# A change to a kernel

A Trainium2 kernel in raw Bass. Each change is traced through the code before it is run; then its result is given, and at the end why.

## The inputs

From the reference program:

~~~python
D_MODEL = 1024
BATCH = 1
SEQ = 256
DEPTH = 1
RET_HEADS = 8
RET_DK = 64
RET_DV = 128
RET_CHUNK = 128
ROPE_BASE = 10000.0
SB_HEADS = 8
SB_DH = 64
SB_BLOCK = 128
PEER_HEADS = 8
N_KEYS = 128
N_EXPERTS = N_KEYS * N_KEYS
PEER_TOPK = 16
PEER_DKEY = 256
PEER_CHUNK = 128
EPS = 1e-6
RET_QK = RET_HEADS * RET_DK
RET_V = RET_HEADS * RET_DV
SB_W = SB_HEADS * SB_DH
IN_SIZES = (RET_QK, RET_QK, RET_V, RET_V, SB_W, SB_W, SB_W, D_MODEL, D_MODEL)
IN_WIDTH = sum(IN_SIZES)
DEPTH_2 = 2
CHUNK = 64
N_MIXERS = 2
N_A_LAYERS = (DEPTH_2 + 1) // 2
N_B_LAYERS = DEPTH_2 // 2
SGU_CHUNK = 2 * CHUNK
SGU_HALF = D_MODEL
SGU_GROUPS = 16
SGU_GROUP_DIM = SGU_HALF // SGU_GROUPS
RWKV_HEAD_DIM = 64
RWKV_HEADS = D_MODEL // RWKV_HEAD_DIM
DECAY_LORA = 64
AAA_LORA = 64
GATE_LORA = 160
GN_EPS = 64e-5
N_SHIFT_MIX = 6
FFN_DIM = 2816
CONV_WIDTH = 3
RMS_EPS = 1e-6
_drawn_inputs = setup_inputs
def setup_inputs(seed=0):
    out = dict(first_inputs(seed))
    for name, value in second_inputs(seed + 1).items():
        if name != "x":
            out[name + "_2"] = value
    return out
def setup_inputs(seed=0):
    import zlib
    import numpy as np
    out = dict(_drawn_inputs(seed))
    spreads = {}
    factors = {'ret_k_norm': 2.995,
     'ret_group_norm': 2.78,
     'sb_q_norm': 3.978,
     'sb_k_norm': 4.257,
     'sgu_b_in_2': 3.666,
     'sgu_g_v_2': 5.213,
     'rwkv_w1_2': 8.0,
     'rwkv_w2_2': 8.0,
     'rwkv_a0_2': 3.331,
     'rwkv_a1_2': 8.0,
     'rwkv_a2_2': 8.0,
     'rwkv_k_k_2': 3.266,
     'rwkv_ln_w_2': 3.01,
     'rwkv_ln_b_2': 7.784,
     'ffn_conv_b_2': 3.216}
    for name, (base, spread) in spreads.items():
        noise = np.random.default_rng([zlib.crc32(name.encode()), seed]).standard_normal(out[name].shape)
        drawn = base * np.exp(spread * noise) if base else spread * noise
        out[name] = __import__('jax').numpy.asarray(drawn.astype(out[name].dtype))
    for name, factor in factors.items():
        out[name] = (out[name] * factor).astype(out[name].dtype)
    return out
~~~

## The kernel

This version passes the check below. Parts that the changes do not touch are left out, as marked.

~~~python
import numpy as np
import concourse.bass as bass
from concourse import mybir
P = 128
D = 1024
KT = D // P
SEQ = 256
TC = SEQ // P
HEADS = 8
DK = 64
DV = 128
N_KEYS = 128
TOPK = 16
SLOTS = HEADS * TOPK
F = 2816
FBLOCKS = F // 256
# ... lines 17 to 34 left out
CONST_AT = {}
# ... lines 36 to 50 left out
UNIT_W = 2048
RAW_SLOTS = 5
HI_SLOTS = 3
# ... lines 54 to 62 left out
SPLIT_UNITS = [n for n in range(N_UNITS) if n not in WHOLE_UNITS]
# ... lines 64 to 68 left out
SLOT_OF = [n % RAW_SLOTS if n < UNIT_AT["LORA1"] else (n - UNIT_AT["LORA1"]) % RAW_SLOTS for n in range(N_UNITS)]
# ... lines 70 to 76 left out
        self.at = {}
        self.next = 0
        self.held = set()
    def hold(self, names):
        self.held = {self.at[n][0] for n in names}
    def take(self, name, fills=1):
        while self.next in self.held:
            self.next = (self.next + 1) % 8
        b = self.next
        self.next = (b + 1) % 8
        self.fills[b] += fills
        self.at[name] = (b, self.uses[b], self.fills[b])
# ... lines 89 to 101 left out
def build(nc, d_x, d_const, d_param, d_rows, d_ring, d_k12, d_u, d_v, d_up, d_down, d_brow, d_final, d_out, upto=99):
    plan = BankPlan()
    sems = {}
    def S(name):
        if name not in sems:
            sems[name] = nc.alloc_semaphore(name)
        return sems[name]
    base = (nc.sbuf_base + 31) // 32 * 32
    total = (nc.sbuf_base + nc.sbuf_bytes_remaining - base) // 4
    def view(name, at, shape, dt=F32):
        return nc.alloc_sbuf_tensor_at(name, [P] + list(shape), dt, offset=base + 4 * at)
    at = 0
# ... lines 114 to 129 left out
    XT_AT = at - KT * SEQ
# ... lines 131 to 135 left out
    RING_AT = at
    SLOT_W = 2 * UNIT_W
# ... lines 138 to 142 left out
    ARENA_AT = RING_AT + (RAW_SLOTS + HI_SLOTS) * UNIT_W
# ... lines 144 to 146 left out
    DECAY_AT = CONST_AT["decay"][0]
# ... lines 148 to 150 left out
    def col(name, j, n=1):
        a = PARAM_AT[name] + j
        return param[:, a:a + n]
# ... lines 154 to 168 left out
    x_hi = view("x_hi", XT_AT, [KT, SEQ], F32R)
# ... lines 170 to 204 left out
    assert RING_AT + HALF_TILES * SEQ == ARENA_AT and a <= U_AT
# ... lines 206 to 211 left out
    x_lo = view("x_lo", DECAY_AT, [KT, SEQ], F32R)
# ... lines 213 to 221 left out
    a_hi = [view(f"a_hi{i}", XT_AT + SEQ * i, [SEQ], F32R) for i in range(2)]
    a_hi_f = [t[:, :].bitcast(F32) for t in a_hi]
    a_lo = [view(f"a_lo{i}", XT_AT + 512 + SEQ * i, [SEQ], F32R) for i in range(2)]
# ... lines 225 to 228 left out
    uT = view("uT", ARENA_AT, [KT, SEQ])
    vv = view("vv", ARENA_AT + 2048, [TC, D])
    y_lo = view("y_lo", ARENA_AT + 4096, [KT, SEQ], F32R)
    y_hi = view("y_hi", ARENA_AT + 6144, [KT, SEQ], F32R)
    x_lo_sgu = view("x_lo_sgu", ARENA_AT + 10240, [KT, SEQ], F32R)
    sq_junk = view("sq_junk", ARENA_AT + 6144, [TC, D])
    ws = view("ws", ARENA_AT + 8192, [16, P])
    acc = view("acc", ARENA_AT, [2, 4, SEQ])
    gate = view("gate", ARENA_AT + 2048, [2, 2, SEQ])
# ... lines 238 to 244 stand in the diff
    assert first_slots == [[2, 3], [0, 1]]
    up_tensors = lambda name, dt: [[[view(f"{name}{l}{i}{v}", raw_at[up_slots[l][2 * i + v]], [KT, 256], dt) for v in range(2)] for i in range(2)] for l in range(2)]
    up_raw, up_lo = up_tensors("up_raw", F32), up_tensors("up_lo", F32R)
    up_hi = [[view(f"up_hi{i}{v}", ARENA_AT + 8192 + SLOT_W * i + HALF_UP * v, [KT, 256], F32R) for v in range(2)] for i in range(2)]
# ... lines 249 to 255 left out
    def unit(name, n, shape=(KT, SEQ), dt=F32):
        return view(name, ARENA_AT + 2048 * n, list(shape), dt)
# ... lines 258 to 272 left out
    clT = view("clT", DECAY_AT, [KT, SEQ])
    starts = view("starts", BROW_AT, [KT * SEQ])
    decT = clT
    incT = view("incT", XT_AT, [KT, SEQ])
# ... lines 277 to 281 left out
    MX_AT, SG_AT = ARENA_AT + 2048, ARENA_AT + 2048 * 9
# ... lines 283 to 318 left out
    PS = [nc.alloc_psum_tensor(f"bank{b}", [P, 512], F32) for b in range(8)]
# ... lines 320 to 336 left out
    def drain(name, ins):
        ins.then_inc(drained[plan.at[name][0]], 1)
# ... lines 339 to 347 left out
    def wait_x(eng, i, c, j):
        if i == 0:
            eng.wait_ge(S(f"x{c}_loaded"), 16)
        elif i % 2:
            wait_drained(eng, ({1: "wo", 3: "so", 5: "wo2"}[i], j, c))
# ... lines 353 to 371 left out
    with nc.Block() as block:
        @block.tensor
        def _(pe):
# ... lines 375 to 380 left out
            def full(name, ins):
                ins.then_inc(filled[plan.at[name][0]], 1)
# ... lines 383 to 385 left out
            def parts(n, kt):
                h = SPLIT_UNITS.index(n)
                hi, lo = (w[:, :].rearrange("p (k n) -> p k n", k=kt) for w in (hi_tile(h), unit_lo[SLOT_OF[n]]))
                return hi, lo, lambda: pe.wait_ge(S("unit_hi_ready"), h + 1), lambda: pe.wait_ge(S("unit_lo_ready"), h + 1)
# ... lines 390 to 406 left out
            def rows_first(name, n, x_hi_, x_lo_, i, groups):
                outs = [fill((name, 0, c)) for c in range(TC)]
                at_ = lambda x, k, c: x[:, k, c * P:(c + 1) * P]
                for g, group in enumerate(groups):
                    units = [parts(n + half, 4) for half in group]
                    for c in range(TC):
                        if c and g == 0 and i:
                            transposes_of_tokens(i, c)
                        for half, (hi, _, wait_hi, _) in zip(group, units):
# ... lines 416 to 423 left out
                    for half, (_, lo, _, wait_lo) in zip(group, units):
# ... lines 425 to 436 left out
            def rows(name, n, j, x_hi_, x_lo_, halves=2, arrived=None, tokens_last=False):
                outs = [fill((name, j, c)) for c in range(TC)]
                for half in range(halves):
                    hi, lo, wait_hi, wait_lo = parts(n + half, 4)
# ... lines 441 to 472 left out
            def cols(name, n, b, x_hi_, x_lo_, arrived=None):
                hi, lo, wait_hi, wait_lo = parts(n, KT)
# ... lines 475 to 489 left out
            def first_cols(name, n, x_hi_, x_lo_, i):
# ... lines 491 to 493 left out
                part = lambda b, m: outs[b][:, m * SEQ:(m + 1) * SEQ]
# ... lines 495 to 636 left out
            for b in range(8):
                used = plan.uses[b]
                pe.wait_ge(drained[b], used)
            def hidden(t, q, first):
# ... lines 641 to 644 left out
                hi, lo = (w.rearrange("p (k e) -> p k e", k=KT) for w in (rows_hi[q % 2][:, :], rows_lo[q][:, :]))
# ... lines 646 to 714 left out
            plan.next = 0
            transposes_of_tokens(2, 0)
            rows_first("sv", UNIT_AT["SV"], x_hi, x_lo_sgu, 2, ([0, 1],))
            pe.wait_ge(S("experts_added"), 4)
            rows("sv", UNIT_AT["SV"] + 2, 1, x_hi, x_lo_sgu)
            for b in range(4):
                cols("su", UNIT_AT["SU"] + b, b, x_hi, x_lo_sgu)
# ... lines 722 to 736 left out
            for j in range(2):
                rows("so", UNIT_AT["SOUT"] + 2 * j, j, y_hi, y_lo, arrived=None if j else y_arrived, tokens_last=j == 1)
            if upto < 6:
                return
            def cols_by_parts(name, n, b, x_hi_, x_lo_, hi_arrived, lo_arrived):
                hi, lo, wait_hi, wait_lo = parts(n, KT)
# ... lines 743 to 746 left out
                for k in range(KT):
                    hi_arrived(k)
                    for m in range(2):
                        mm(out_(m), tile(hi, k, m), x_hi_[:, k, :], start=k == 0 and m == 0, stop=False, skip_group_check=True)
                wait_lo()
                for k in range(KT):
                    for m in range(2):
                        mm(out_(m), tile(lo, k, m), x_hi_[:, k, :], start=False, stop=False, skip_group_check=True)
                for k in range(KT):
                    lo_arrived(k)
                    for m in range(2):
                        t = mm(out_(m), tile(hi, k, m), x_lo_[:, k, :], start=False, stop=k == KT - 1, skip_group_check=True)
# ... lines 759 to 765 stand in the diff
                for b in set(range(8)) - turned:
                    pe.wait_ge(drained[b], plan.uses[b])
# ... lines 768 to 808 stand in the diff
                    parts = [(h_hi, down_hi, None), (h_lo, down_hi, "h_lo_ready"), (h_hi, down_lo, "down_lo_ready")]
                    if last:
                        parts = [parts[0], parts[2], parts[1]]
                    places = [(c, b) for c in range(TC) for b in range(2)]
                    for open_ in [[p] for p in places] if last else [places]:
                        for part, (h, w, ready) in enumerate(parts):
                            if part:
                                pe.wait_ge(S(ready), n + (base_ + 1))
                            for m in range(2):
                                for c, b in open_:
                                    t = mm(PS[4 + 2 * c + b][:, :], h[s][:, m, c * P:(c + 1) * P], w[s][:, m, b * 512:(b + 1) * 512],
# ... lines 820 to 833 stand in the diff
            if upto < 7:
                return
            plan.next = 0
            transposes_of_norm(4)
            plan.hold([("xt", 4, b) for b in range(4)])
# ... lines 839 to 868 left out
            for b in range(4):
# ... lines 870 to 873 left out
                if b == 0:
# ... lines 875 to 879 left out
                    plan.hold([])
# ... lines 881 to 1056 left out
            def turned(th):
                pe.wait_ge(S("ys_ready"), 2 * th + 2)
                for b in range(2):
                    o = fill(("yt", th, b), 2)
                    ends = [None, None]
                    for j in range(4):
                        for half in range(2):
                            for par in range(2):
                                r = head(par)
                                at_ = j * P + half * RCH
                                ends[par] = mm(o[r, at_:at_ + RCH], ys[r, 2 * th + half, 4 * b + j, :], ident[r, r], start=True, stop=True)
                    full_by_heads(("yt", th, b), ends)
            def out_rows(j, c):
                o = fill(("wo2", j, c))
                for half in range(2):
                    n = UNIT_AT["WO"] + 2 * j + half
                    hi, lo, wait_hi, wait_lo = parts(n, 4)
# ... lines 1074 to 1076 left out
                    for k in range(4):
                        mm(o[:, :], tokens(yg_hi, k), hi[:, k, :], start=half == 0 and k == 0, stop=False)
                    wait_drained(pe, ("yt", c, half))
                    for k in range(4):
                        mm(o[:, :], tokens(yg_lo, k), hi[:, k, :], start=False, stop=False)
                    wait_lo()
                    for k in range(4):
                        t = mm(o[:, :], tokens(yg_hi, k), lo[:, k, :], start=False, stop=half == 1 and k == 3)
                    if half:
                        full(("wo2", j, c), t)
                    elif c == TC - 1:
                        t.then_inc(S("first_half_done"), 1)
                        halves_done[0] += 1
                        release[n] = (S("first_half_done"), halves_done[0])
                if c == TC - 1:
# ... lines 1092 to 1099 stand in the diff
        @block.sync
        def _(sp):
            def load(n, free=False):
                if BEFORE[n] is not None and not free:
                    wait_released(sp, BEFORE[n])
# ... lines 1105 to 1135 left out
            if upto >= 4:
# ... lines 1137 to 1146 left out
                for n in range(RAW_SLOTS):
# ... lines 1148 to 1150 left out
                    if upto >= 5:
                        sp.wait_ge(S("rows_used"), HALF_TILES)
                        load(UNIT_AT["SV"] + n, free=True)
                    v_rounds(rounds[n], rounds[n + 1])
            if upto >= 5:
                sp.wait_ge(S("rows_used"), N_KEYS)
                sp.dma_start(b_v[:, :], d_brow[:, 0:1024]).then_inc(S("b_v_loaded"), 16)
                sp.dma_start(b_s[:, :, :], d_brow[:, 2048:3072].rearrange("p (m t) -> p m t", m=8)).then_inc(S("b_s_loaded"), 16)
                sp.dma_start(ln_w[:, :, :], d_brow[:, 1024:1536].rearrange("p (m v) -> p m v", m=8)).then_inc(S("ln_loaded"), 16)
                sp.dma_start(ln_b[:, :, :], d_brow[:, 1536:2048].rearrange("p (m v) -> p m v", m=8)).then_inc(S("ln_loaded"), 16)
                for n in range(UNIT_AT["SV"] + RAW_SLOTS, UNIT_AT["LORA1"]):
# ... lines 1162 to 1171 stand in the diff
                        sp.wait_ge(S("down_done"), free)
                    sp.dma_start(whole(down_raw[s]), d_down[l][n].rearrange("p (m n) -> p m n", m=2)).then_inc(S(f"down{s}_loaded"), 16)
                before = UNIT_AT["WO" if l else "SOUT"]
                if l == 0:
                    wait_released(sp, UNIT_AT["WS"])
                up(0, 0, None, 0)
                wait_released(sp, before)
                up(0, 0, None, 1)
                for j in range(2):
                    wait_filled(sp, ("wo2" if l else "so", j, 1))
# ... lines 1182 to 1192 stand in the diff
                feed_loads(0)
# ... lines 1194 to 1202 stand in the diff
                for c in range(TC):
                    for j in range(2):
                        wait_drained(sp, ("v", j, c))
                sp.wait_ge(S("kk_ready"), 1)
                for c in range(NRC):
# ... lines 1208 to 1234 left out
        def _(act):
            A = nc.scalar.activation
            step = Steps(act, S("act_steps"))
            def norm_sums(i, before_last=None):
# ... lines 1239 to 1242 left out
                for n, (c, j) in enumerate(order):
# ... lines 1244 to 1247 left out
                    A(XN[:, c, w], X[:, c, w], ACT.Square, scale=1.0 / 32, accum_out=norm_ss(i, c, j)).then_inc(S("norm_ss"), 1)
                    if j:
                        act.wait_ge(S("norm_ss"), 4 * i + n + 1)
                        act.wait_ge(S("norm_ms"), 2 * i + c + 1)
                        A(norm_sd(i, c), norm_ss(i, c, 1), ACT.Sqrt, bias=norm_ss(i, c, 0)).then_inc(S("norm_sd"), 1)
            def hi_of(name, dst, gain=None):
                o = wait_filled(act, name)
                for m in range(2):
                    scale = 1.0 if gain is None else col(gain[0], gain[1] + m)
                    t = A(dst[:, m, :], o[:, m * SEQ:(m + 1) * SEQ], ACT.Copy, scale=scale)
                t.then_inc(S("turned_hi"), 1)
                hi_made[name] = len(hi_made) + 1
            def norm_split(i, gain, banks=range(4)):
                for b in banks:
                    o = wait_filled(act, ("xt", i, b))
                    for k, w, part in turned_parts(i, b, o):
                        t = A(x_hi[:, k, w], part, ACT.Copy, scale=col(gain, k))
                    t.then_inc(S("x_hi_ready"), 1)
            made = [0]
            def units_ahead(last):
                while made[0] <= last:
                    n = made[0]
                    made[0] += 1
                    if n in WHOLE_UNITS:
# ... lines 1272 to 1276 left out
                    A(hi_tile(h)[:, :], unit_raw[SLOT_OF[n]][:, :], ACT.Copy).then_inc(S("unit_hi_ready"), 1)
            def copy(name, dst):
                o = wait_filled(act, name)
                drain(name, A(dst, o[:, :], ACT.Copy))
# ... lines 1281 to 1286 left out
            for j in range(N_WIN):
# ... lines 1288 to 1304 left out
                if 8 <= j <= 11:
                    for h in (2 * j - 16, 2 * j - 15):
                        o = wait_filled(act, ("ry", h))
                        drain(("ry", h), A(Y[:, :, h * DV:(h + 1) * DV], o[:, 0:256].rearrange("p (c e) -> p c e", c=TC), ACT.Copy))
                if j == 10:
                    hi_of(("sb", 0), sb_hi[:, 0:2, :])
                if j in (8, 10):
                    act.wait_ge(S("minus_abs_ready"), (j - 6) // 2)
                    step(A(SP[:, :, :], SP[:, :, :], ACT.Exp))
                    A(SP[:, :, :], SP[:, :, :], ACT.Ln, bias=C("ones")[:, 0:1]).then_inc(S("ln_ready"), 1)
# ... lines 1315 to 1341 left out
            def hidden_gelu(t, q):
                act.wait_ge(S("hidden_filled"), t + 1)
                A(table[:, t, :], PS[q % 4][:, 0:SEQ], ACT.Gelu_apprx_tanh).then_inc(S("hidden_used"), 1)
            def hidden_gelu_in_bank(t, q):
                act.wait_ge(S("hidden_filled"), t + 1)
                A(PS[q % 4][:, 0:SEQ], PS[q % 4][:, 0:SEQ], ACT.Gelu_apprx_tanh).then_inc(S("gelu_ready"), 1)
            def hidden_round(i, first=False):
                for q in range(ROWS_RING):
# ... lines 1350 to 1354 left out
                    A(rows_hi[q % 2][:, :], rows_raw[q][:, :], ACT.Copy).then_inc(S("u_hi_ready"), 1)
# ... lines 1356 to 1365 left out
            def half_round(i, in_bank=ROWS_RING):
                for q in range(ROWS_RING):
# ... lines 1368 to 1370 left out
                    A(rows_hi[q % 2][:, :], rows_raw[q][:, :], ACT.Copy).then_inc(S("u_hi_ready"), 1)
# ... lines 1372 to 1379 left out
            def output_round(i, first=False):
                for q in range(ROWS_RING):
# ... lines 1382 to 1385 left out
                    A(rows_hi[q % 2][:, :], rows_raw[q][:, :], ACT.Copy).then_inc(S("v_hi_ready"), 1)
# ... lines 1387 to 1389 left out
                    A(a_hi[q % 2][:, :], table[:, t, :], ACT.Copy).then_inc(S("a_hi_ready"), 1)
# ... lines 1391 to 1413 left out
            for b in range(4):
                o = wait_filled(act, ("su", b))
                for m in range(2):
                    t = A(uT[:, 2 * b + m, :], o[:, m * SEQ:(m + 1) * SEQ], ACT.Gelu, bias=col("b_u", 2 * b + m))
                drain(("su", b), t)
            units_ahead(UNIT_AT["SOUT"])
            for b in range(4):
# ... lines 1421 to 1423 left out
                A(y_hi[:, 2 * b:2 * b + 2, :], PS[plan.at[("sp", b)][0]][:, :], ACT.Copy).then_inc(S("y_hi_ready"), 1)
# ... lines 1425 to 1428 left out
            def feed_forward(l):
                base_ = FBLOCKS * l
                at_ = PARAM_AT[f"conv{l}"]
                before = (16 * 6 * l, 16 * 5 * l)
                def hi_up(n, s, turn, half=None):
                    for v in range(2) if half is None else (half,):
                        act.wait_ge(S(f"up{s}{v}_loaded"), turn + (before[s] + 16))
                        A(whole(up_hi[s][v]), whole(up_raw[l][s][v]), ACT.Copy).then_inc(S(f"up_hi{v}_ready"), 1)
                def hi_down(n, s, turn):
# ... lines 1438 to 1451 stand in the diff
                hi_up(0, 0, 0, 0)
                norm_sums(3 + 2 * l, lambda: hi_up(0, 0, 0, 1))
                norm_split(3 + 2 * l, f"norm_ffn{l}")
                hi_up(1, 1, 0)
# ... lines 1456 to 1462 left out
                with act.Fori(1, FBLOCKS // 2 - 1) as i:
# ... lines 1464 to 1469 left out
                block_(FBLOCKS - 3, 0, False)
                hi_up(FBLOCKS - 1, 0, 16 * (FBLOCKS // 2))
                hi_down(FBLOCKS - 2, 1, 16 * (FBLOCKS // 2 - 1))
                block_(FBLOCKS - 2, 1, False)
                hi_down(FBLOCKS - 1, 0, 16 * (FBLOCKS // 2))
                block_(FBLOCKS - 1, 0, False)
# ... lines 1476 to 1478 left out
            act.wait_ge(S("down_done"), FBLOCKS - 1)
            units_ahead(UNIT_AT["K"])
            norm_sums(4)
            for b in range(4):
                o = wait_filled(act, ("xt", 4, b))
                A(XT[:, 2 * b:2 * b + 2, :], o[:, :].rearrange("p (m t) -> p m t", m=2), ACT.Copy).then_inc(S("xt_copied"), 1)
            def mix_hi_of(name):
                _, x, _ = mixes[MIX.index(name)]
                for k in range(KT):
                    act.wait_ge(S("mix_ready"), KT * MIX.index(name) + k + 1)
                    A(splits[name][0][:, k, :], x[:, k, :], ACT.Copy, scale=col("norm_mix1", k)).then_inc(S("mx_hi_ready"), 1)
# ... lines 1490 to 1493 left out
            drain(("lora1",), A(lora[64:128, 0, :], o[64:128, 0:SEQ], ACT.Copy))
# ... lines 1495 to 1544 left out
            A(incT[:, :, :], clT[:, :, :], ACT.Exp, scale=-DECAY_SCALE).then_inc(S("exp_ready"), 1)
            act.wait_ge(S("cl_before_ready"), 1)
            A(sgT[:, :, :], sgT[:, :, :], ACT.Exp, scale=DECAY_SCALE).then_inc(S("exp_ready"), 1)
            A(decT[:, :, :], clT[:, :, :], ACT.Exp, scale=DECAY_SCALE).then_inc(S("exp_ready"), 1)
# ... lines 1549 to 1579 left out
            def bonus_sums(c):
                o = wait_filled(act, ("bo", c))
                drain(("bo", c), A(bonus[:, c, :], o[:, 0:PAIRS], ACT.Copy))
# ... lines 1583 to 1614 left out
            def yg_hi_of(th):
                for b in range(2):
                    act.wait_ge(S("yg_ready"), 2 * th + b + 1)
                    o = PS[plan.at[("yt", th, b)][0]]
                    A(yg_hi[:, 4 * b:4 * b + 4, th * P:(th + 1) * P], o[:, :].rearrange("p (j t) -> p j t", j=4), ACT.Copy).then_inc(S("yg_hi_ready"), 1)
# ... lines 1620 to 1629 left out
        def _(ve):
# ... lines 1631 to 1664 left out
            def lo_of(name, dst, hi, gain=None):
                o = wait_filled(ve, name)
                ve.wait_ge(S("turned_hi"), hi_made[name])
                for m in range(2):
                    src = o[:, m * SEQ:(m + 1) * SEQ]
                    hi_m = hi[:, m, :].bitcast(F32)
                    if gain is None:
                        t = V.tensor_tensor(dst[:, m, :], src, hi_m, ALU.subtract)
                    else:
                        t = V.scalar_tensor_tensor(dst[:, m, :], src, col(gain[0], gain[1] + m), hi_m, ALU.mult, ALU.subtract)
                drain(name, t)
            def norm_split(i, gain, x_lo_):
                for b in range(4):
                    o = wait_filled(ve, ("xt", i, b))
                    wait_x_hi(ve, i, b)
                    for k, w, part in turned_parts(i, b, o):
                        t = V.scalar_tensor_tensor(x_lo_[:, k, w], part, col(gain, k), x_hi[:, k, w].bitcast(F32), ALU.mult, ALU.subtract)
                    drain(("xt", i, b), t)
            def copy(name, dst):
                o = wait_filled(ve, name)
                drain(name, V.tensor_copy(dst, o[:, :]))
            def add_rows(name):
                def add(c, j):
                    o = wait_filled(ve, (name, j, c))
                    x = X[:, c, j * 512:(j + 1) * 512]
# ... lines 1690 to 1699 left out
            def head_norm(s):
# ... lines 1701 to 1718 left out
                part = [tmp[:, n // 2, (n % 2) * 512:(n % 2 + 1) * 512].rearrange("p (c h f) -> p c h f", c=TC, h=HEADS) for n in range(4)]
                x1, x2 = x[:, :, :, 0:half], x[:, :, :, half:DK]
                wave = lambda t: bc(t.unsqueeze(2), [TC, HEADS, half])
                for dst, src, t in ((part[0], x1, cos), (part[1], x2, sin), (part[2], x1, sin), (part[3], x2, cos)):
                    step.mark(V.tensor_tensor(dst, src, wave(t), ALU.mult))
                step.sync()
                step.mark(V.tensor_tensor(x1, part[0], part[1], ALU.subtract))
                V.tensor_tensor(x2, part[2], part[3], ALU.add).then_inc(S("qk_ready"), 1)
# ... lines 1727 to 1754 left out
            def stick_weights(half):
                for h in range(4):
                    o = wait_filled(ve, ("cum", 4 * half + h))
                    drain(("cum", 4 * half + h), V.tensor_tensor(Z[:, h, :], Z[:, h, :], o[:, 0:384], ALU.subtract))
# ... lines 1759 to 1840 left out
            for c in range(TC):
# ... lines 1842 to 1860 left out
                V.tensor_tensor(g4, best[:, c, :, :], bc(best[:, c, :, 0:1], [HEADS, TOPK]), ALU.subtract).then_inc(S("margin_ready"), 1)
# ... lines 1862 to 1898 left out
            def hidden_into_table(t, q, groups):
# ... lines 1900 to 1902 left out
                V.tensor_tensor(h, PS[q % 4][:, 0:SEQ], h, ALU.mult).then_inc(S("hidden_used"), 1)
            def gates_into_table(n, q, first=False, last=False):
# ... lines 1905 to 1909 left out
                V.tensor_tensor(h, PS[6 + q % 2][:, :].rearrange("p (q n) -> p n q", q=4), h, ALU.mult).then_inc(S("gates_applied"), 1)
# ... lines 1911 to 1926 left out
            with ve.Fori(0, N_KEYS // ROWS_RING) as i:
                for q in range(ROWS_RING):
                    ve.wait_ge(S("v_hi_ready"), i * ROWS_RING + (q + 1))
                    V.tensor_tensor(rows_lo[q][:, :], rows_raw[q][:, :], rows_hi_f[q % 2], ALU.subtract).then_inc(S("v_lo_ready"), 1)
            def add_open_banks(sem, turn, ready, count):
                def add(c, h):
# ... lines 1933 to 1935 left out
                    V.tensor_tensor(x, PS[4 + 2 * c + h][:, :], x, ALU.add).then_inc(S(sem), 1)
# ... lines 1937 to 1958 left out
            def y_lo_of(b):
                ve.wait_ge(S("y_hi_ready"), b + 1)
                drain(("sp", b), V.tensor_tensor(y_lo[:, 2 * b:2 * b + 2, :], PS[plan.at[("sp", b)][0]][:, :],
                                                 y_hi[:, 2 * b:2 * b + 2, :].bitcast(F32), ALU.subtract))
            for b in range(4):
                o = wait_filled(ve, ("sp", b))
                for m in range(2):
                    n = 2 * b + m
                    y = o[:, m * SEQ:(m + 1) * SEQ].rearrange("p (c t) -> p c t", c=TC)
                    step.mark(V.scalar_tensor_tensor(y, y, col("g_v", n), bc(b_s[:, n, :].unsqueeze(1), [TC, P]), ALU.mult, ALU.add))
# ... lines 1969 to 1977 left out
            def feed_forward(l):
                base_ = FBLOCKS * l
                at_ = PARAM_AT[f"conv{l}"]
                def lo_up(n, s):
# ... lines 1982 to 1999 stand in the diff
                    V.tensor_tensor(whole(h_raw[s]), gate[:, s, :, :], acc[:, s, 2:4, :], ALU.mult).then_inc(S("h_raw_ready"), 1)
                    ve.wait_ge(S("h_hi_ready"), n + (base_ + 1))
                    V.tensor_tensor(whole(h_lo[s]), whole(h_raw[s]), as_f32(h_hi[s]), ALU.subtract).then_inc(S("h_lo_ready"), 1)
                norm_rows(3 + 2 * l, add_rows("wo2" if l else "so"))
                norm_split(3 + 2 * l, f"norm_ffn{l}", xf_lo)
# ... lines 2005 to 2010 left out
                with ve.Fori(1, FBLOCKS // 2 - 1) as i:
# ... lines 2012 to 2015 left out
                block_(FBLOCKS - 3, 0, False)
                lo_up(FBLOCKS - 1, 0)
                block_(FBLOCKS - 2, 1, False)
                block_(FBLOCKS - 1, 0, False)
                return add_open_banks("ffn_added", l + 1, "down_done", base_ + FBLOCKS)
# ... lines 2021 to 2025 left out
            for b in range(4):
# ... lines 2027 to 2030 left out
                V.tensor_tensor(XX[:, two, 1:SEQ], o[:, :, 0:SEQ - 1], XT[:, two, 1:SEQ], ALU.subtract).then_inc(S("xx_ready"), 1)
                V.tensor_scalar(XX[:, two, 0:1], XT[:, two, 0:1], -1.0, None, ALU.mult).then_inc(S("xx_ready"), 1)
            ve.wait_ge(S("xx_ready"), 8)
            def mixed(name):
                _, x, mu = mixes[MIX.index(name)]
                for k in range(KT):
                    t = V.scalar_tensor_tensor(x[:, k, :], XX[:, k, :], col("mu", 8 * mu + k), turned[k], ALU.mult, ALU.add)
                    t.then_inc(S("mix_ready"), 1)
            def mix_lo_of(name):
                hi, lo = splits[name]
                _, x, _ = mixes[MIX.index(name)]
                for k in range(KT):
                    ve.wait_ge(S("mx_hi_ready"), KT * SPLIT.index(name) + k + 1)
                    V.scalar_tensor_tensor(lo[:, k, :], x[:, k, :], col("norm_mix1", k), hi[:, k, :].bitcast(F32), ALU.mult, ALU.subtract).then_inc(S("mx_lo_ready"), 1)
            mixed("K")
            mix_lo_of("K")
            V.tensor_scalar(one_less_ka, col("k_a", 0, KT), -1.0, 1.0, ALU.mult, ALU.add).then_inc(S("one_less_ka_ready"), 1)
# ... lines 2048 to 2062 left out
            V.tensor_tensor(sgT[:, :, :], clT[:, :, :], sgT[:, :, :], ALU.subtract).then_inc(S("cl_before_ready"), 1)
# ... lines 2064 to 2184 left out
            def yg_of(th):
                for b in range(2):
                    o = wait_filled(ve, ("yt", th, b))[:, :].rearrange("p (j t) -> p j t", j=4)
                    V.tensor_tensor(o, o, gT[:, 4 * b:4 * b + 4, th * P:(th + 1) * P], ALU.mult).then_inc(S("yg_ready"), 1)
            def yg_lo_of(th):
                for b in range(2):
                    ve.wait_ge(S("yg_hi_ready"), 2 * th + b + 1)
                    w = (slice(None), slice(4 * b, 4 * b + 4), slice(th * P, (th + 1) * P))
                    o = PS[plan.at[("yt", th, b)][0]][:, :].rearrange("p (j t) -> p j t", j=4)
                    drain(("yt", th, b), V.tensor_tensor(yg_lo[w], o, yg_hi[w].bitcast(F32), ALU.subtract))
# ... lines 2195 to 2201 left out
            drain(("y_", c), V.tensor_tensor(ys[:, c, :, :], o, bc(each(64, c).unsqueeze(2), [PAIRS, DK]), ALU.subtract))
# ... lines 2203 to 2215 left out
        def _(g):
# ... lines 2217 to 2229 left out
            def unit_lo_piece(n, i, pieces):
                w = slice(i * UNIT_W // pieces, (i + 1) * UNIT_W // pieces)
                hi = hi_tile(SPLIT_UNITS.index(n))[:, w].bitcast(F32)
# ... lines 2233 to 2241 left out
            with g.Fori(0, N_KEYS // ROWS_RING) as i:
                for q in range(ROWS_RING):
                    g.wait_ge(S("u_hi_ready"), i * ROWS_RING + (q + 1))
                    nc.gpsimd.tensor_tensor(rows_lo[q][:, :], rows_raw[q][:, :], rows_hi_f[q % 2], ALU.subtract).then_inc(S("u_lo_ready"), 1)
            if upto < 4:
                return
            def activations_lo(i, q):
                g.wait_ge(S("a_hi_ready"), i * ROWS_RING + (q + 1))
                nc.gpsimd.tensor_tensor(a_lo[q % 2][:, :], table[:, i * ROWS_RING + q, :], a_hi_f[q % 2], ALU.subtract).then_inc(S("a_lo_ready"), 1)
# ... lines 2251 to 2268 left out
            def feed_forward(l):
                base_ = FBLOCKS * l
                def lo_up(n, s):
                    g.wait_ge(S("up_hi1_ready"), n + (base_ + 1))
                    nc.gpsimd.tensor_tensor(whole(up_lo[l][s][1]), whole(up_raw[l][s][1]), as_f32(up_hi[s][1]), ALU.subtract).then_inc(S("up_lo1_ready"), 1)
                def lo_down(n, s):
                    g.wait_ge(S("down_hi_ready"), n + (base_ + 1))
                    nc.gpsimd.tensor_tensor(whole(down_lo[s]), whole(down_raw[s]), as_f32(down_hi[s]), ALU.subtract).then_inc(S("down_lo_ready"), 1)
# ... lines 2277 to 2293 left out
            gain = col("norm_mix1", 0, KT)
# ... lines 2295 to 2300 left out
            TT(lora1[:, 0, :, :, :], lora1[:, 0, :, :, :], bc(gain.unsqueeze(2).unsqueeze(3), [KT, 2, DK]), ALU.mult).then_inc(S("lora1_scaled"), 1)
# ... lines 2302 to 2343 left out
def _constants():
    out = np.zeros((P, CONST_W), np.float32)
    def put(name, a):
        at, w = CONST_AT[name]
# ... lines 2348 to 2372 left out
def _layout(inputs):
# ... lines 2374 to 2384 left out
    for unit, n, at in ((lora1, "rwkv_w1_2", 0), (lora1, "rwkv_a1_2", 512), (gate1, "rwkv_g1_2", 0)):
# ... lines 2386 to 2412 left out
    up = f["ffn_w_up_2"].reshape(2, KT, P, 2, FBLOCKS, 256).transpose(0, 4, 2, 3, 1, 5).reshape(2, FBLOCKS, P, 4 * D)
# ... lines 2414 to 2437 left out
~~~

## The check

Each version is built for the chip and then run in the instruction-level simulator with its race detector on. The run must end, and the outputs must be finite and agree with the reference within bounds. A version can fail by a data race, a semaphore race, a deadlock, NaN or inf, wrong values, a read of memory that it has not written, or a refusal by the build. The simulator fills memory that was never written with NaN and refuses most reads of bytes that still belong to an earlier tile.

## Change 1, to the kernel above

~~~diff
--- before.py
+++ after.py
@@ -238,7 +238,9 @@
     h_raw = [view(f"h_raw{i}", ARENA_AT + 3072 + 512 * i, [2, SEQ]) for i in range(2)]
     h_lo = [view(f"h_lo{i}", ARENA_AT + 3072 + 512 * i, [2, SEQ], F32R) for i in range(2)]
     h_hi = [view(f"h_hi{i}", ARENA_AT + 4096 + 512 * i, [2, SEQ], F32R) for i in range(2)]
-    xf_lo = view("xf_lo", ARENA_AT + 6144, [KT, SEQ], F32R)
+    xf_lo = view("xf_lo", DECAY_AT, [KT, SEQ], F32R)
+    x_lo_hi = view("x_lo_hi", DECAY_AT, [2, XT_AT - DECAY_AT], F32R)
+    x_both = lambda k: x_lo_hi[:, :, k * SEQ:(k + 1) * SEQ]
     HALF_UP = 2048
     first_slots = [[(SLOT_OF[UNIT_AT[n]] + 4) % RAW_SLOTS, SLOT_OF[UNIT_AT[n]]] for n in ("SOUT", "WO")]
     up_slots = [f + [n for n in range(4) if n not in f] for f in first_slots]
@@ -759,7 +761,7 @@
                 full((name, b), t)
                 release_when_filled(n, (name, b))
             def feed_forward(l):
-                plan.held = {0, 1} | {plan.at[("wo2" if l else "so", 1, c)][0] for c in range(TC)}
+                plan.held = {0, 1, 2, 3} | {plan.at[("wo2" if l else "so", 1, c)][0] for c in range(TC)}
                 transposes_of_norm(3 + 2 * l)
                 plan.held = set()
                 turned = {plan.at[("xt", 3 + 2 * l, b)][0] for b in range(4)}
@@ -768,41 +770,39 @@
                 base_ = FBLOCKS * l
                 def first_up(n, s):
                     tile = lambda w, v, m, k: w[s][v][:, k, m * P:(m + 1) * P]
-                    part = lambda v, m: PS[2 * s + v][:, m * SEQ:(m + 1) * SEQ]
                     both = [(v, m) for v in range(2) for m in range(2)]
                     for v in range(2):
                         pe.wait_ge(S(f"up_hi{v}_ready"), n + (base_ + 1))
                     for k in range(KT):
                         wait_x_hi(pe, 3 + 2 * l, k // 2)
                         for v, m in both:
-                            mm(part(v, m), tile(up_hi, v, m, k), x_hi[:, k, :], start=k == 0 and m == 0, stop=False, skip_group_check=True)
+                            mm(PS[2 * v + m][:, SEQ:], tile(up_hi, v, m, k), x_hi[:, k, :], start=k == 0, stop=False, skip_group_check=True)
                     for k in range(KT):
                         wait_x_lo(pe, 3 + 2 * l, k // 2)
                         for v, m in both:
-                            mm(part(v, m), tile(up_hi, v, m, k), xf_lo[:, k, :], start=False, stop=False, skip_group_check=True)
+                            mm(PS[2 * v + m][:, 0:SEQ], tile(up_hi, v, m, k), xf_lo[:, k, :], start=False, stop=False, skip_group_check=True)
                     for v in range(2):
                         pe.wait_ge(S(f"up_lo{v}_ready"), n + (base_ + 1))
                         for m in range(2):
                             for k in range(KT):
-                                t = mm(part(v, m), tile(up_lo[l], v, m, k), x_hi[:, k, :], start=False, stop=k == KT - 1, skip_group_check=True)
-                    t.then_inc(S("up_filled"), 1)
-                def up(n, s, reuse):
-                    if reuse is not None:
-                        pe.wait_ge(S("up_used"), reuse)
+                                t = mm(PS[2 * v + m][:, SEQ:], tile(up_lo[l], v, m, k), x_hi[:, k, :], start=False, stop=k == KT - 1, skip_group_check=True)
+                            t.then_inc(S("up_filled"), 1)
+                def up(n, s, before):
                     for v in range(2):
                         pe.wait_ge(S(f"up_hi{v}_ready"), n + (base_ + 1))
                         for m in range(2):
-                            o = PS[2 * s + v][:, m * SEQ:(m + 1) * SEQ]
+                            j = 2 * v + m
+                            o = PS[j]
+                            pe.wait_ge(S("up_used"), before * 4 + (4 * base_ + j + 1))
                             tile = lambda w, k: w[s][v][:, k, m * P:(m + 1) * P]
                             lo = up_lo[l]
                             for k in range(KT):
-                                mm(o, tile(up_hi, k), x_hi[:, k, :], start=k == 0, stop=False)
-                                mm(o, tile(up_hi, k), xf_lo[:, k, :], start=False, stop=False)
+                                mm(o[:, :], tile(up_hi, k), x_both(k), start=k == 0, stop=False, skip_group_check=True)
                             if m == 0:
                                 pe.wait_ge(S(f"up_lo{v}_ready"), n + (base_ + 1))
                             for k in range(KT):
-                                t = mm(o, tile(lo, k), x_hi[:, k, :], start=False, stop=k == KT - 1)
-                    t.then_inc(S("up_filled"), 1)
+                                t = mm(o[:, SEQ:], tile(lo, k), x_hi[:, k, :], start=False, stop=k == KT - 1, skip_group_check=True)
+                            t.then_inc(S("up_filled"), 1)
                 def down(n, s, first=False, last=False):
                     pe.wait_ge(S("h_hi_ready"), n + (base_ + 1))
                     pe.wait_ge(S("down_hi_ready"), n + (base_ + 1))
@@ -820,14 +820,14 @@
                                            start=first and part == 0 and m == 0, stop=last and part == 2 and m == 1, skip_group_check=True)
                         t.then_inc(S("down_done" if places[-1] in open_ else "first_rows_summed"), 1)
                 first_up(0, 0)
-                up(1, 1, None)
+                up(1, 1, 0)
                 down(0, 0, first=True)
-                up(2, 0, base_ + 1)
+                up(2, 0, 1)
                 down(1, 1)
                 with pe.Fori(1, FBLOCKS // 2) as i:
-                    up(i * 2 + 1, 1, i * 2 + base_)
+                    up(i * 2 + 1, 1, i * 2)
                     down(i * 2, 0)
-                    up(i * 2 + 2, 0, i * 2 + (base_ + 1))
+                    up(i * 2 + 2, 0, i * 2 + 1)
                     down(i * 2 + 1, 1)
                 down(FBLOCKS - 1, 0, last=True)
             feed_forward(0)
@@ -1092,8 +1092,10 @@
                     release_when_filled(n, ("wo2", j, c))
             for th in range(2):
                 turned(th)
+                plan.next = 2 * th
                 for j in range(2):
                     out_rows(j, th)
+                plan.next = 5
             if upto < 8:
                 return
             feed_forward(1)
@@ -1162,10 +1164,10 @@
                     load(n)
             def feed_loads(l):
                 base_ = FBLOCKS * l
-                def up(n, s, free, half=None):
-                    if free is not None:
-                        sp.wait_ge(S("up_filled"), free)
+                def up(n, s, used, half=None):
                     for v in range(2) if half is None else (half,):
+                        if used is not None:
+                            sp.wait_ge(S("up_filled"), used * 4 + (4 * base_ + 2 * v + 2))
                         sp.dma_start(whole(up_raw[l][s][v]), d_up[l][n][:, v * HALF_UP:(v + 1) * HALF_UP].rearrange("p (k n) -> p k n", k=KT)).then_inc(S(f"up{s}{v}_loaded"), 16)
                 def down(n, s, free):
                     if free is not None:
@@ -1182,11 +1184,11 @@
                 up(1, 1, None)
                 down(0, 0, None)
                 down(1, 1, None)
-                up(2, 0, base_ + 1)
+                up(2, 0, 0)
                 with sp.Fori(1, FBLOCKS // 2) as i:
-                    up(i * 2 + 1, 1, i * 2 + base_)
+                    up(i * 2 + 1, 1, i * 2 - 1)
                     down(i * 2, 0, i * 2 + (base_ - 1))
-                    up(i * 2 + 2, 0, i * 2 + (base_ + 1))
+                    up(i * 2 + 2, 0, i * 2)
                     down(i * 2 + 1, 1, i * 2 + base_)
                 down(FBLOCKS - 1, 0, base_ + FBLOCKS - 2)
             if upto >= 6:
@@ -1194,9 +1196,9 @@
             if upto >= 7:
                 for n in range(UNIT_AT["LORA1"], UNIT_AT["WO"]):
                     if n == UNIT_AT["LORA1"]:
-                        sp.wait_ge(S("up_filled"), FBLOCKS - 1)
+                        sp.wait_ge(S("up_filled"), 4 * FBLOCKS - 4)
                     elif n == UNIT_AT["LORA1"] + 2:
-                        sp.wait_ge(S("up_filled"), FBLOCKS)
+                        sp.wait_ge(S("up_filled"), 4 * FBLOCKS)
                     elif n == UNIT_AT["LORA1"] + 4:
                         sp.wait_ge(S("down_done"), FBLOCKS)
                     load(n, free=n < UNIT_AT["LORA1"] + RAW_SLOTS)
@@ -1438,14 +1440,15 @@
                     act.wait_ge(S(f"down{s}_loaded"), turn + (before[s] + 16))
                     A(whole(down_hi[s]), whole(down_raw[s]), ACT.Copy).then_inc(S("down_hi_ready"), 1)
                 def block_(n, s, first):
-                    act.wait_ge(S("up_filled"), n + (base_ + 1))
                     if not first:
                         act.wait_ge(S("h_raw_ready"), n + (base_ - 1))
                     for j in range(4):
-                        z = PS[2 * s + j // 2][:, (j % 2) * SEQ:(j % 2 + 1) * SEQ]
+                        act.wait_ge(S("up_filled"), n * 4 + (4 * base_ + j + 1))
+                        A(acc[:, s, j, :], PS[j][:, 0:SEQ], ACT.Copy).then_inc(S("tap2_ready"), 1)
+                        act.wait_ge(S("z_added"), n * 4 + (4 * base_ + j + 1))
                         tap = lambda k: param[:, bass.ds(n * 16 + (at_ + 4 * j + k), 1)]
-                        A(acc[:, s, j, :], z, ACT.Identity, scale=tap(2), bias=tap(3)).then_inc(S("tap2_ready"), 1)
-                    act.wait_ge(S("gate_conv"), n + (base_ + 1))
+                        A(acc[:, s, j, :], PS[j][:, SEQ:], ACT.Identity, scale=tap(2), bias=tap(3)).then_inc(S("tap2_ready"), 1)
+                    act.wait_ge(S("up_used"), n * 4 + (4 * base_ + 2))
                     A(gate[:, s, :, :], acc[:, s, 0:2, :], ACT.Silu).then_inc(S("silu_ready"), 1)
                     act.wait_ge(S("h_raw_ready"), n + (base_ + 1))
                     A(whole(h_hi[s]), whole(h_raw[s]), ACT.Copy).then_inc(S("h_hi_ready"), 1)
@@ -1982,18 +1985,16 @@
                     ve.wait_ge(S("up_hi0_ready"), n + (base_ + 1))
                     V.tensor_tensor(whole(up_lo[l][s][0]), whole(up_raw[l][s][0]), as_f32(up_hi[s][0]), ALU.subtract).then_inc(S("up_lo0_ready"), 1)
                 def block_(n, s, first):
-                    ve.wait_ge(S("tap2_ready"), n * 4 + 4 * (base_ + 1))
-                    z = [PS[2 * s + j // 2][:, (j % 2) * SEQ:(j % 2 + 1) * SEQ] for j in range(4)]
                     tap = lambda j, k: param[:, bass.ds(n * 16 + (at_ + 4 * j + k), 1)]
                     for j in range(4):
-                        V.scalar_tensor_tensor(acc[:, s, j, 1:SEQ], z[j][:, 0:SEQ - 1], tap(j, 1), acc[:, s, j, 1:SEQ], ALU.mult, ALU.add).then_inc(S("tap1_ready"), 1)
-                    ve.wait_ge(S("tap1_ready"), n * 4 + 4 * (base_ + 1))
-                    for j in range(4):
-                        t = V.scalar_tensor_tensor(acc[:, s, j, 2:SEQ], z[j][:, 0:SEQ - 2], tap(j, 0), acc[:, s, j, 2:SEQ], ALU.mult, ALU.add)
-                        if j == 1:
-                            t.then_inc(S("gate_conv"), 1)
-                    t.then_inc(S("up_used"), 1)
-                    ve.wait_ge(S("up_used"), n + (base_ + 1))
+                        z = PS[j][:, SEQ:]
+                        ve.wait_ge(S("tap2_ready"), n * 8 + (8 * base_ + 2 * j + 1))
+                        V.tensor_tensor(z, z, acc[:, s, j, :], ALU.add).then_inc(S("z_added"), 1)
+                        ve.wait_ge(S("tap2_ready"), n * 8 + (8 * base_ + 2 * j + 2))
+                        V.scalar_tensor_tensor(acc[:, s, j, 1:SEQ], z[:, 0:SEQ - 1], tap(j, 1), acc[:, s, j, 1:SEQ], ALU.mult, ALU.add).then_inc(S("tap1_ready"), 1)
+                        ve.wait_ge(S("tap1_ready"), n * 4 + (4 * base_ + j + 1))
+                        V.scalar_tensor_tensor(acc[:, s, j, 2:SEQ], z[:, 0:SEQ - 2], tap(j, 0), acc[:, s, j, 2:SEQ], ALU.mult, ALU.add).then_inc(S("up_used"), 1)
+                    ve.wait_ge(S("up_used"), n * 4 + 4 * (base_ + 1))
                     ve.wait_ge(S("silu_ready"), n + (base_ + 1))
                     if not first:
                         ve.wait_ge(S("down_done"), n + (base_ - 1))
~~~

### Trace

1. The hunks, in order.
- Views: `xf_lo` moves from `ARENA_AT + 6144` to `DECAY_AT`. New `x_lo_hi` of shape `[2, XT_AT - DECAY_AT]` at `DECAY_AT`, sliced by `x_both(k)`.
- PE `plan.held`: banks 0 to 3 held, formerly 0 and 1.
- PE `first_up`/`up`: output j = 2v+m takes all of `PS[j]`, lo product in `0:SEQ`, hi product in `SEQ:`. `up_filled` rises 4 per block. New per-bank wait on `up_used`.
- PE calls: `before` = 0, 1, 2i, 2i+1.
- PE `wo2`: `plan.next = 2 * th`, then `5`.
- SP `up`: per-half wait on `up_filled`. The LORA1 waits are scaled by 4.
- ACT `block_`: a copy of `PS[j][:, 0:SEQ]`, a wait on new `z_added`, the tap. `gate_conv` replaced by `up_used`.
- DVE `block_`: in-place add into `PS[j][:, SEQ:]`, per-j waits.

2. `x_both(k)`. Row 0 starts at `DECAY_AT + k*256`, which is `xf_lo[:, k, :]`. Row 1 starts `XT_AT - DECAY_AT` elements later, at `XT_AT + k*256`, which is `x_hi[:, k, :]`. The moving operand is [128, 2, 256], 512 columns, one bank; lo lands in `0:SEQ`, hi in `SEQ:`, matching the readers. The bytes are written under the names `xf_lo` (DVE `norm_split`) and `x_hi` (ACT `norm_split`), both F32R. `first_up` waits on all of them with `wait_x_hi` and `wait_x_lo` for `k // 2` = 0..3, ahead of every `up` on PE's queue. The size of `XT_AT - DECAY_AT` is set in lines left out; the slices need at least 2048, and `x_lo` of 2048 words at `DECAY_AT` is live beside `x_hi`.

3. Is `DECAY_AT` free when DVE writes `xf_lo`? For l=0 the SGU uses `x_lo_sgu`, not `x_lo`. For l=1 a tenant is `clT`/`decT`. Its readers feed the recurrence that produces `ys`, then `yt`, `wo2`, and the `xt` 5 banks that DVE waits for before the write. The individual readers of `decT` are left out. In the other direction, `clT` is written after DVE has waited on `down_done` `base_ + FBLOCKS`, which follows all `up` matmuls since the Trainium skill's "PSUM — Partial Sum Buffer" states that matmuls start and complete in program order.

4. Written-bits. `first_up`: `start=k == 0` on `PS[j][:, SEQ:]` clears the bits of the whole bank. The first `0:SEQ` matmul has `start=False`, finds clear bits and overwrites; k=1..7 add. The third part adds onto `SEQ:`, whose bits the first part set. Each bank has a single start. In `up`, the k=0 matmul covers all 512 columns with start, so DVE's earlier in-place write is overwritten. The sum is hi·x_lo in one half and hi·x_hi + lo·x_hi in the other, the same three products as before.

5. PE waits, FBLOCKS = 11. `up_used` rises once per (n, j), the value after bank j of block n being `4*(base_+n) + j + 1`. `up(n)` with `before = n-1` waits for exactly that value of block n-1: `up(1)` waits 1..4, `up(3)` (i=1, before 2) waits 9..12, `up(10)` (i=4, before 9) waits 37..40. For l=1, `up(1)` waits 45..48. `first_up` has no such wait; line 766 waits `drained` for banks outside `turned`.

6. Is `turned` clear of banks 0 to 3? l=0: `plan.next = 0` before the SGU. Holding 0..3 plus two `so` banks leaves at least two banks free. The bodies of `transposes_of_norm` and `fill` are left out, so the number of takes is not visible. If the `so` j=1 banks lie within 0..3, four banks 4..7 remain. For l=1 the new lines place `wo2` at banks 0,1 (th=0) and 2,3 (th=1), so the held set is {0,1,2,3} and `xt` starts at `plan.next = 5`, taking 5,6,7,4. The second `turned` starts at 5 and takes 5,6, clear of `wo2` banks 2,3; `out_rows` looks up `yt` banks by name. `fill` on banks 0..3 goes through `take` and the plan's use counts. With too few free banks for l=0, two `xt` names would share a bank, and the printed lines cannot show whether that happens.

7. ACT against DVE on one bank. With `t = 8*(base_+n) + 2j`: ACT copy waits `up_filled` ≥ 4n+j+1 and raises `tap2_ready` to t+1. DVE's add waits t+1 and raises `z_added`. ACT's tap waits `z_added` and raises t+2. DVE tap1 waits t+2, tap0 waits `tap1_ready`. Bank j is touched strictly in turn: PE, ACT, DVE, ACT, DVE, DVE, then PE after `up_used`. ACT's copy of bank j+1 runs beside DVE on bank j, a different bank. The add has one PSUM tensor as input and output, fp32, and one SBUF input, which is legal. The tap overwrites `acc[:, s, j]` after the add read it, closed by `z_added`. The Silu waits `up_used` ≥ 4n+2, after j=0,1. The removed block-level `up_filled` wait is replaced per j; `h_raw_ready` n-1 still guards `acc[s]` against block n-2.

8. Overwrite of weight buffers. `up_hi[s]` for block n+2 is rewritten by ACT `hi_up`, which waits on the load; SP issues half v after `up_filled` ≥ 4·used+2v+2 with used = n: `up(2,0,0)` waits 2 and 4, `up(3,1,1)` waits 6 and 8, `up(10,0,8)` waits 34 and 36. Is half 0 free at value 2 in `first_up`? All hi reads precede the lo part, and value 2 follows the lo matmuls of v=0. In `up`, value 2 ends v=0. `up_lo` aliases `up_raw`, so the same wait covers it. LORA1 waits 40 and 44 are the ends of blocks 9 and 10.

9. A cycle? PE order: `first_up(0)`, `up(1)`, `down(0)`, `up(2)`. `up(1)` needs `up_used` of block 0, `up_hi` 1 and `up_lo` 1. ACT runs `hi_up(1, 1, 0)` before block 0. Formerly `up(1)` needed `up_lo0_ready` 2 before `down(0)` as well. The tails show the pattern: ACT `block_(8)`, `hi_up(10)`, `hi_down(9)`, `block_(9)`; DVE `block_(8)`, `lo_up(10)`, `block_(9)`. `block_(9)` needs `up(9)`, which needs `up_used` of block 8, complete earlier in DVE's `block_(8)`, and `hi_up(9)`, ahead of `block_(8)`. `hi_up(10)` needs `up(8)` filled. DVE `block_(9)` waits `down_done` 8, from `down(7)`, which PE issues before `up(9)`. `down(8)` needs `h_lo` 8 from DVE `block_(8)`. PE `up(10)` needs block 9's taps, which need `up(9)`. No wait points backwards.

10. Semaphore ambiguity. `up_filled`, `tap2_ready`, `z_added` and `up_used` each have one incrementing engine, in order, and totals 88, 176, 88, 88 over both layers.

11. Weighing. No printed line yields a fault. The riskiest new access is the `x_both(k)` read under a third name, closed by the `wait_x_hi`/`wait_x_lo` waits in `first_up`; next is bank j's turn-taking, closed by the `up_used` wait. The residual doubts are the bank placement for l=0 and the last `decT` readers, both in lines left out. The forecast is a pass.

Verdict before the run: it passes the check (chance of passing: 66 in 100).

### Result

The version read memory that it had not written, or went out of bounds.

~~~text
RuntimeError: Attempt to read data for sbuf tensor x_lo_hi_143 (id: 100) accessed memory that's potentially conflicting with
  - x_hi_77 (line 112, 
~~~

## Trying a fix

The message refuses a read through `x_lo_hi_143` (id 100) because its bytes still belong to `x_hi_77`; it is cut after "line 112," so further owners may follow. `up` reads `x_both(k)`, a slice of `x_lo_hi`, but nothing writes that tensor. ACT's `norm_split` writes row 1 under `x_hi`, and DVE's writes row 0 under `xf_lo`, so row 0 has the same slip. Matching addresses and waits do not pass ownership. The change's new `x_lo_hi` view set this off. A repair can make the feed-forward's writers and readers use one tensor. Slices of `x_lo_hi` do this and keep the 512-column matmul. The switch is confined to norms 3 and 5, because other stages use `x_hi` in lines left out.

~~~diff
--- before.py
+++ after.py
@@ -239,6 +239,6 @@
     h_lo = [view(f"h_lo{i}", ARENA_AT + 3072 + 512 * i, [2, SEQ], F32R) for i in range(2)]
     h_hi = [view(f"h_hi{i}", ARENA_AT + 4096 + 512 * i, [2, SEQ], F32R) for i in range(2)]
-    xf_lo = view("xf_lo", DECAY_AT, [KT, SEQ], F32R)
     x_lo_hi = view("x_lo_hi", DECAY_AT, [2, XT_AT - DECAY_AT], F32R)
+    xf_lo, xf_hi = [x_lo_hi[:, i, 0:KT * SEQ].rearrange("p (k t) -> p k t", k=KT) for i in range(2)]
     x_both = lambda k: x_lo_hi[:, :, k * SEQ:(k + 1) * SEQ]
     HALF_UP = 2048
@@ -777,5 +777,5 @@
                         wait_x_hi(pe, 3 + 2 * l, k // 2)
                         for v, m in both:
-                            mm(PS[2 * v + m][:, SEQ:], tile(up_hi, v, m, k), x_hi[:, k, :], start=k == 0, stop=False, skip_group_check=True)
+                            mm(PS[2 * v + m][:, SEQ:], tile(up_hi, v, m, k), xf_hi[:, k, :], start=k == 0, stop=False, skip_group_check=True)
                     for k in range(KT):
                         wait_x_lo(pe, 3 + 2 * l, k // 2)
@@ -786,5 +786,5 @@
                         for m in range(2):
                             for k in range(KT):
-                                t = mm(PS[2 * v + m][:, SEQ:], tile(up_lo[l], v, m, k), x_hi[:, k, :], start=False, stop=k == KT - 1, skip_group_check=True)
+                                t = mm(PS[2 * v + m][:, SEQ:], tile(up_lo[l], v, m, k), xf_hi[:, k, :], start=False, stop=k == KT - 1, skip_group_check=True)
                             t.then_inc(S("up_filled"), 1)
                 def up(n, s, before):
@@ -802,5 +802,5 @@
                                 pe.wait_ge(S(f"up_lo{v}_ready"), n + (base_ + 1))
                             for k in range(KT):
-                                t = mm(o[:, SEQ:], tile(lo, k), x_hi[:, k, :], start=False, stop=k == KT - 1, skip_group_check=True)
+                                t = mm(o[:, SEQ:], tile(lo, k), xf_hi[:, k, :], start=False, stop=k == KT - 1, skip_group_check=True)
                             t.then_inc(S("up_filled"), 1)
                 def down(n, s, first=False, last=False):
@@ -1261,8 +1261,9 @@
                 hi_made[name] = len(hi_made) + 1
             def norm_split(i, gain, banks=range(4)):
+                hi = xf_hi if i in (3, 5) else x_hi
                 for b in banks:
                     o = wait_filled(act, ("xt", i, b))
                     for k, w, part in turned_parts(i, b, o):
-                        t = A(x_hi[:, k, w], part, ACT.Copy, scale=col(gain, k))
+                        t = A(hi[:, k, w], part, ACT.Copy, scale=col(gain, k))
                     t.then_inc(S("x_hi_ready"), 1)
             made = [0]
@@ -1678,9 +1679,10 @@
                 drain(name, t)
             def norm_split(i, gain, x_lo_):
+                hi = xf_hi if i in (3, 5) else x_hi
                 for b in range(4):
                     o = wait_filled(ve, ("xt", i, b))
                     wait_x_hi(ve, i, b)
                     for k, w, part in turned_parts(i, b, o):
-                        t = V.scalar_tensor_tensor(x_lo_[:, k, w], part, col(gain, k), x_hi[:, k, w].bitcast(F32), ALU.mult, ALU.subtract)
+                        t = V.scalar_tensor_tensor(x_lo_[:, k, w], part, col(gain, k), hi[:, k, w].bitcast(F32), ALU.mult, ALU.subtract)
                     drain(("xt", i, b), t)
             def copy(name, dst):
~~~

For norms 3 and 5 both halves are now written and read as slices of `x_lo_hi`, at the same addresses and behind the same waits, so ownership agrees. No space or semaphore count changes. The remaining risks are a check that covers the gap between the two rows, and faults that the refusal hid: the bank placement for l=0 and the last readers of `decT`. A pass is more likely than not. Chance of passing: 72 in 100.

The patched version passed the check.

The run bears out the ownership cause and shows nothing further refused; the patched version was not run on a chip. The patch only quiets the check: addresses, waits and arithmetic stay, and the change loses nothing. No run tested one hunk alone. Slicing at the `view("x_hi", ...)` line was another, untested place.

## Why change 1 failed

The rule comes from the check's description: most reads of bytes that still belong to an earlier tile are refused. The message shows that ownership goes by tensor. Before the change `first_up` and `up` read `x_hi` and `xf_lo` under the names that the two `norm_split` functions write, which protected these lines. By the code only the checker objects: the bytes were written, and the waits in `first_up` precede every `up` on PE's queue (not run on a chip). The bodies of `wait_x_hi` and `wait_x_lo` are left out; the patched version passed with the same waits.

The trace in hindsight. Step 2 reached the spot and passed over it: "The bytes are written under the names `xf_lo` (DVE `norm_split`) and `x_hi` (ACT `norm_split`)". The step tested addresses, sizes and ordering, but not ownership. Step 11 named the read under a third name and took the waits to close it, but waits settle order, not which tensor owns the bytes. Its opening claim, "No printed line yields a fault", is therefore false.

The printed code showed it: `view` calls `nc.alloc_sbuf_tensor_at(name, ...)`, so `x_lo_hi` is a new tensor, and in the printed code of the failing version it appears after its definition only in `x_both`, never as an output.

The counts in steps 5, 8 and 10 recount correctly. The bank placement and `decT` order that the trace doubted are unchanged in the patched version, which passed.

To carry over. When a change adds an SBUF tensor at a fixed offset that overlays tensors already in use, check that the bytes of each read through it were last written through that same tensor or a view of it. Equal addresses and correct semaphore waits alone do not satisfy the simulator's ownership check; slices of one tensor for writers and readers do.
